# A change to a kernel

A Trainium2 kernel in Tile. Each change is traced through the code before it is run; then its result is given, and at the end why.

## The inputs

From the reference program:

~~~python
D_MODEL = 2048
BATCH = 1
SEQ = 1024
DEPTH = 1
D_MIX = D_MODEL
D_GMLP = D_MIX // 2
D_LRU = D_MIX - D_GMLP
CHUNK = 128
GMLP_HEAD_DIM = 128
N_GMLP_HEADS = D_GMLP // GMLP_HEAD_DIM
LRU_BLOCK = 128
N_LRU_BLOCKS = D_LRU // LRU_BLOCK
CONV_WIDTH = 4
LRU_C = 8.0
D_PLE = 256
EPS = 1e-6
D_IN_PROJ = 3 * D_GMLP + 2 * D_LRU
kernel_name = "hymba_gmlp_rglru_sandwich_ple"
_first_inputs = setup_inputs
_narrow_inputs = setup_inputs
~~~

The reference program's inputs, by name, type and shape:

~~~text
x: float32 [1, 1024, 2048]
p: float32 [1, 1, 1024, 256]
pre_g: float32 [1, 2048]
w_in: float32 [1, 2048, 5120]
gmlp_ln_g: float32 [1, 1024]
gmlp_ln_b: float32 [1, 1024]
gmlp_ws: float32 [1, 8, 128, 128]
gmlp_bs: float32 [1, 8, 128]
conv_w: float32 [1, 4, 1, 1024]
conv_b: float32 [1, 1024]
w_a: float32 [1, 8, 128, 128]
b_a: float32 [1, 8, 128]
w_x: float32 [1, 8, 128, 128]
b_x: float32 [1, 8, 128]
lam: float32 [1, 1024]
gmlp_out_g: float32 [1, 1024]
lru_out_g: float32 [1, 1024]
w_out: float32 [1, 2048, 2048]
post_g: float32 [1, 2048]
w_pe: float32 [1, 256, 2048]
w_pg: float32 [1, 2048, 2048]
~~~

## The kernel

This version passes the check below. Lines that stand in the diff are not repeated here, as marked.

~~~python
from contextlib import ExitStack
import concourse.bass as bass
import concourse.tile as tile
from concourse import mybir
from concourse.masks import make_identity
from concourse._compat import with_exitstack
F32 = mybir.dt.float32
F32R = mybir.dt.float32r
AF = mybir.ActivationFunctionType
ALU = mybir.AluOpType
P = 128
T = 1024
D = 2048
NK = D // P
# ... lines 15 to 20 stand in the diff
_n = 0
for _name, _w in _COLS:
    _OFF[_name] = _n
    _n += _w
NCOL = _n
@with_exitstack
def block_kernel(ctx: ExitStack, tc: tile.TileContext, xT, pT, w_z, w_v, w_o, w_g, w_e,
                 wsT, w_ax, cols, bs, outT):
    nc = tc.nc
# ... lines 30 to 139 stand in the diff
        nc.vector.reciprocal(out=z, in_=z)
        nc.vector.tensor_tensor(out=z, in0=z, in1=y, op=ALU.mult)
        nc.vector.tensor_tensor(out=z2, in0=z, in1=z, op=ALU.mult)
        nc.vector.memset(q, 1.0 / 19.0)
        for d in (17, 15, 13, 11, 9, 7, 5, 3, 1):
            nc.vector.tensor_tensor(out=q, in0=q, in1=z2, op=ALU.mult)
            nc.vector.tensor_scalar(out=q, in0=q, scalar1=1.0 / d, scalar2=None, op0=ALU.add)
        nc.vector.tensor_tensor(out=q, in0=q, in1=z, op=ALU.mult)
        nc.vector.tensor_scalar(out=z2, in0=lam, scalar1=-1.0, scalar2=0.0, op0=ALU.mult, op1=ALU.max)
# ... lines 149 to 244 stand in the diff
            for h in range(4 * n, 4 * n + 4):
# ... lines 246 to 389 stand in the diff
    from concourse.bass_utils import run_bass_kernel_spmd
    f = {k: np.asarray(v) for k, v in inputs.items()}
    def blocks(w):
        k, n = w.shape
        return w.reshape(k // P, P, n // P, P).transpose(2, 1, 0, 3).reshape(n // P, P, k)
    w_in = f["w_in"][0]
    wz = np.concatenate([w_in[:, :1024], w_in[:, 2048:]], axis=1)
    w_out = np.concatenate([f["w_out"][0][1024:], f["w_out"][0][:1024]], axis=0)
    cols = {
        "pre_g": f["pre_g"][0].reshape(16, P).T,
        "ln_g": f["gmlp_ln_g"][0].reshape(8, P).T,
        "ln_b": f["gmlp_ln_b"][0].reshape(8, P).T,
        "conv_w": f["conv_w"][0].reshape(4, 8, P).transpose(2, 1, 0).reshape(P, 32),
        "conv_b": f["conv_b"][0].reshape(8, P).T,
        "b_a": f["b_a"][0].T,
        "b_x": f["b_x"][0].T,
        "lam": f["lam"][0].reshape(8, P).T,
        "gmlp_out_g": f["gmlp_out_g"][0].reshape(8, P).T,
        "lru_out_g": f["lru_out_g"][0].reshape(8, P).T,
        "post_g": f["post_g"][0].reshape(16, P).T,
    }
    arrays = {
        "xT": f["x"][0].T.reshape(NK, P, T),
        "pT": f["p"][0, 0].T.reshape(2, P, T),
        "w_z": blocks(wz),
        "w_v": w_in[:, 1024:2048].reshape(NK, P, 2, 512).transpose(2, 0, 1, 3),
        "w_o": blocks(w_out),
# ... lines 417 to 428 stand in the diff
    with tile.TileContext(nc) as tc:
        block_kernel(tc, *args)
    r = run_bass_kernel_spmd(nc, [arrays], core_ids=[0])
    out = r.results[0]["outT"]
    return np.ascontiguousarray(out.reshape(D, T).T).reshape(1, T, D)
~~~

## The check

Each version is built for the chip and then run in the instruction-level simulator with its race detector on. The run must end, and the outputs must be finite and agree with the reference within bounds. A version can fail by a data race, a semaphore race, a deadlock, NaN or inf, wrong values, a read of memory that it has not written, or a refusal by the build. The simulator fills memory that was never written with NaN and refuses most reads of bytes that still belong to an earlier tile. Tile gives a tile its slot at its first write; tiles of one tag take their slots in the order in which the code first writes them, while other ready work may be reordered; a deadlock over slots is found when the kernel is built. The race detector takes semaphore waits and drains, with what follows from them, as order. Queue order serves between TensorE's matmuls and transposes, except in the row-tile case below; on another engine it does not order a compute instruction's write after an earlier compute instruction's read, whatever the distance. It also counts as data races, when nothing orders them, two engines on one PSUM bank and 32-partition quadrant, reads included; two matmuls from different row tiles of one tiling mode into one bank and quadrant; and two Pool instructions in which different Q7 cores both read or both write the same 16 partitions, the cores being counted from each operand's start partition. A wait on an engine's compute instruction covers its earlier compute instructions. Most reads of SBUF or PSUM bytes last written under another tensor's name are refused, padding included.

## Change 1, to the kernel above

~~~diff
--- before.py
+++ after.py
@@ -15,6 +15,8 @@
 NH = 8
 TH = 512
 EPS = 1e-6
+N_T4 = 15
+N_PE = 3
 _COLS = [("pre_g", 16), ("ln_g", 8), ("ln_b", 8), ("conv_w", 32), ("conv_b", 8), ("b_a", 8),
          ("b_x", 8), ("lam", 8), ("gmlp_out_g", 8), ("lru_out_g", 8), ("post_g", 16)]
 _OFF = {}
@@ -30,110 +32,127 @@
     cpool = ctx.enter_context(tc.tile_pool(name="const", bufs=1))
     apool = ctx.enter_context(tc.tile_pool(name="act", bufs=NK))
     wpool = ctx.enter_context(tc.tile_pool(name="wts", bufs=1))
+    tpool = ctx.enter_context(tc.tile_pool(name="t4", bufs=N_T4))
     zp = ctx.enter_context(tc.tile_pool(name="zp", bufs=3, space=bass.MemoryType.PSUM))
     gp = ctx.enter_context(tc.tile_pool(name="gp", bufs=2, space=bass.MemoryType.PSUM))
     dpool = ctx.enter_context(tc.tile_pool(name="spill", bufs=1, space=bass.MemoryType.DRAM))
-    y_d = [dpool.tile([P, T], F32, name=f"y_d{i}") for i in range(NK)]
-    m_d = [dpool.tile([P, T], F32, name=f"m_d{i}") for i in range(NH)]
+    y_d = [dpool.tile([P, T], F32, name=f"y_d{i}") for i in range(NH)]
     o_d = [dpool.tile([P, T], F32, name=f"o_d{i}") for i in range(NK)]
     cv = cpool.tile([P, NCOL], F32, name="cv")
-    ones = cpool.tile([P, P], F32, name="ones")
+    ones_r = cpool.tile([P, P], F32R, name="ones_r")
+    ones = ones_r.bitcast(F32)
     ident = cpool.tile([P, P], F32, name="ident")
     def col(name, i):
         o = _OFF[name] + i
         return cv[:, o:o + 1]
-    def load_w(src):
-        raw = wpool.tile([P, 512], F32, tag="raw", bufs=3, name="w_raw")
+    def t4(name, dtype=F32, shape=(P, T)):
+        return tpool.tile(list(shape), dtype, tag="t4", name=name)
+    HALF = [slice(0, TH), slice(TH, T)]
+    def split(hi, lo, src, scale=None):
+        if scale is None:
+            nc.scalar.activation(out=hi, in_=src, func=AF.Copy)
+            nc.vector.tensor_tensor(out=lo, in0=src, in1=hi.bitcast(F32), op=ALU.subtract)
+        else:
+            nc.scalar.activation(out=hi, in_=src, func=AF.Copy, scale=scale)
+            nc.vector.scalar_tensor_tensor(out=lo, in0=src, scalar=scale, in1=hi.bitcast(F32),
+                                           op0=ALU.mult, op1=ALU.subtract)
+    def load_w(src, n=512):
+        raw = wpool.tile([P, n], F32, tag="raw", bufs=3, name="w_raw")
         nc.sync.dma_start(out=raw, in_=src)
-        hl = wpool.tile([P, 2, 512], F32R, tag="hl", bufs=6, name="w_hl")
-        nc.scalar.activation(out=hl[:, 0], in_=raw, func=AF.Copy)
-        nc.vector.tensor_tensor(out=hl[:, 1], in0=raw, in1=hl[:, 0].bitcast(F32), op=ALU.subtract)
+        hl = wpool.tile([P, 2, n], F32R, tag="hl", bufs=6, name="w_hl")
+        split(hl[:, 0], hl[:, 1], raw)
         return hl
-    def split_act(src, scale, name):
-        a = apool.tile([P, 2, T], F32R, tag="act", name=name)
-        if scale is None:
-            nc.scalar.activation(out=a[:, 0], in_=src, func=AF.Copy)
-            nc.vector.tensor_tensor(out=a[:, 1], in0=src, in1=a[:, 0].bitcast(F32), op=ALU.subtract)
-        else:
-            nc.scalar.activation(out=a[:, 0], in_=src, func=AF.Copy, scale=scale)
-            nc.vector.scalar_tensor_tensor(out=a[:, 1], in0=src, scalar=scale,
-                                           in1=a[:, 0].bitcast(F32), op0=ALU.mult, op1=ALU.subtract)
-        return a
-    def mm6(ps, hl, j, a, first, last):
+    def act_tile(name):
+        return apool.tile([P, 2, T], F32R, tag="act", name=name)
+    def mms(ps, hl, j, a, first, last, halves=(0, 1)):
         wh, wl = hl[:, 0, j * P:(j + 1) * P], hl[:, 1, j * P:(j + 1) * P]
-        for h in range(2):
-            s = slice(h * TH, (h + 1) * TH)
-            nc.tensor.matmul(ps[:, s], lhsT=wh, rhs=a[:, 0, s], start=first, stop=False)
-        for h in range(2):
-            s = slice(h * TH, (h + 1) * TH)
-            nc.tensor.matmul(ps[:, s], lhsT=wh, rhs=a[:, 1, s], start=False, stop=False)
-        for h in range(2):
-            s = slice(h * TH, (h + 1) * TH)
-            nc.tensor.matmul(ps[:, s], lhsT=wl, rhs=a[:, 0, s], start=False, stop=last)
-    def block(w, b, acts, n=NK):
+        for n, (w, x) in enumerate(((wh, a[0]), (wh, a[1]), (wl, a[0]))):
+            for h in halves:
+                nc.tensor.matmul(ps[:, HALF[h]], lhsT=w, rhs=x[:, HALF[h]],
+                                 start=first and n == 0, stop=last and n == 2)
+    def hl_of(a):
+        return (a[:, 0], a[:, 1])
+    def block(w, b, acts, n=NK, by_half=None):
         ps = zp.tile([P, T], F32, tag="z", name="z")
-        for c in range(0, n, 4):
-            m = min(4, n - c)
-            hl = load_w(w[b][:, c * P:(c + m) * P]) if m == 4 else load_w2(w[b])
-            for j in range(m):
-                mm6(ps, hl, j, acts[c + j], c + j == 0, c + j == n - 1)
+        hls = []
+        for h in ((0, 1),) if by_half is None else ((0,), (1,)):
+            for k in range(n):
+                c = k // 4
+                if len(hls) == c:
+                    m = min(4, n - 4 * c) * P
+                    hls.append(load_w(w[b][:, 4 * c * P:4 * c * P + m], m))
+                mms(ps, hls[c], k % 4, hl_of(acts[k]), k == 0, k == n - 1, h)
+            if by_half is not None:
+                by_half(ps, h[0])
         return ps
-    def load_w2(src):
-        raw = wpool.tile([P, 256], F32, tag="raw", bufs=3, name="w_raw")
-        nc.sync.dma_start(out=raw, in_=src)
-        hl = wpool.tile([P, 2, 256], F32R, tag="hl", bufs=6, name="w_hl")
-        nc.scalar.activation(out=hl[:, 0], in_=raw, func=AF.Copy)
-        nc.vector.tensor_tensor(out=hl[:, 1], in0=raw, in1=hl[:, 0].bitcast(F32), op=ALU.subtract)
-        return hl
-    def group(wbs, get_act, hook=None):
+    def group(wbs, get_act, hook=None, staged=0):
         pss = [zp.tile([P, T], F32, tag="z", name="z") for _ in wbs]
-        acts = [get_act(0)]
+        acts = []
+        def need(k):
+            while len(acts) < min(NK, k + 1):
+                acts.append(get_act(len(acts)))
+        need(0)
         for c in range(0, NK, 4):
             hls = [load_w(w[b][:, c * P:(c + 4) * P]) for w, b in wbs]
-            for j in range(4):
-                while len(acts) < min(NK, c + j + 3):
-                    acts.append(get_act(len(acts)))
-                for ps, hl in zip(pss, hls):
-                    mm6(ps, hl, j, acts[c + j], c + j == 0, c + j == NK - 1)
-                if hook is not None:
-                    hook(c + j)
+            for halves in ((0,), (1,)) if c < staged else ((0, 1),):
+                for k in range(c, c + 4):
+                    need(k + 2)
+                    for ps, hl in zip(pss, hls):
+                        mms(ps, hl, k - c, hl_of(acts[k]), k == 0, k == NK - 1, halves)
+                    if hook is not None and halves[-1] == 1:
+                        hook(k)
         return pss, acts
-    def rsqrt_small(dst, src, pool, n):
-        s = pool.tile([P, n], F32, tag="rs_s", name="rs_s")
+    def rsqrt_small(dst, src, n):
+        s = cpool.tile([P, n], F32, tag=f"rs_s{n}", bufs=2, name="rs_s")
         nc.scalar.activation(out=s, in_=src, func=AF.Sqrt)
         nc.vector.reciprocal(out=dst, in_=s)
         nc.vector.tensor_tensor(out=s, in0=dst, in1=dst, op=ALU.mult)
         nc.vector.tensor_tensor(out=s, in0=s, in1=src, op=ALU.mult)
         nc.vector.tensor_scalar(out=s, in0=s, scalar1=-0.5, scalar2=1.5, op0=ALU.mult, op1=ALU.add)
         nc.vector.tensor_tensor(out=dst, in0=dst, in1=s, op=ALU.mult)
-    def rms_small(acc, n, dst):
+    def rms_small(accs, n, dst):
+        m = dst.shape[1]
         ps = gp.tile([P, TH], F32, tag="g", name="g")
-        for j in range(8):
-            nc.tensor.matmul(ps[:, j:j + 1], lhsT=acc[:, j * P:(j + 1) * P], rhs=ones[:, 0:1],
-                             start=True, stop=True)
-        v = cpool.tile([P, 8], F32, tag="rms_v", name="rms_v")
-        nc.vector.tensor_scalar(out=v, in0=ps[:, 0:8], scalar1=1.0 / n, scalar2=EPS,
+        for j in range(m):
+            for i, acc in enumerate(accs):
+                nc.tensor.matmul(ps[:, j:j + 1], lhsT=acc[:, j * P:(j + 1) * P], rhs=ones[:, 0:1],
+                                 start=i == 0, stop=i == len(accs) - 1)
+        v = cpool.tile([P, m], F32, tag=f"rms_v{m}", bufs=2, name="rms_v")
+        nc.vector.tensor_scalar(out=v, in0=ps[:, 0:m], scalar1=1.0 / n, scalar2=EPS,
                                 op0=ALU.mult, op1=ALU.add)
-        rsqrt_small(dst, v, cpool, 8)
-    def spread(src, dst, pool, tag="diag", bufs=1):
-        dg = pool.tile([P, 8, P], F32, tag=tag, bufs=bufs, name="diag")
-        nc.vector.tensor_tensor(out=dg, in0=ident.unsqueeze(1).broadcast_to([P, 8, P]),
-                                in1=src.unsqueeze(2).broadcast_to([P, 8, P]), op=ALU.mult)
+        rsqrt_small(dst, v, m)
+    def spread(src):
+        hi = cpool.tile([P, 4], F32R, tag="sp_hi", bufs=2, name="sp_hi")
+        lo = cpool.tile([P, 4], F32R, tag="sp_lo", bufs=2, name="sp_lo")
+        split(hi, lo, src)
+        dg = t4("diag", F32R, (P, 2, 4, P))
+        ps = gp.tile([P, TH], F32, tag="g", name="g")
+        for i, r in enumerate((hi, lo)):
+            nc.vector.tensor_tensor(out=dg[:, i], in0=ident.unsqueeze(1).broadcast_to([P, 4, P]),
+                                    in1=r.bitcast(F32).unsqueeze(2).broadcast_to([P, 4, P]), op=ALU.mult)
+            nc.tensor.matmul(ps, lhsT=ones_r, rhs=dg[:, i].rearrange("p a b -> p (a b)"),
+                             start=i == 0, stop=i == 1)
+        return ps
+    def spread_sb(src, name):
+        dst = t4(name)
         for h in range(2):
-            ps = gp.tile([P, TH], F32, tag="g", name="g")
-            nc.tensor.matmul(ps, lhsT=ones, rhs=dg[:, 4 * h:4 * h + 4, :], start=True, stop=True)
-            nc.scalar.activation(out=dst[:, h * TH:(h + 1) * TH], in_=ps, func=AF.Copy)
+            nc.scalar.activation(out=dst[:, HALF[h]], in_=spread(src[:, 4 * h:4 * h + 4]), func=AF.Copy)
+        return dst
+    def add_sq(acc, src, tmp, first):
+        if first:
+            nc.scalar.activation(out=acc, in_=src, func=AF.Square)
+        else:
+            nc.scalar.activation(out=tmp, in_=src, func=AF.Square)
+            nc.gpsimd.tensor_tensor(out=acc, in0=acc, in1=tmp, op=ALU.add)
     nc.scalar.dma_start(out=cv, in_=cols)
-    nc.vector.memset(ones, 1.0)
     make_identity(nc, ident)
-    lam = cv[:, _OFF["lam"]:_OFF["lam"] + 8]
+    nc.vector.tensor_scalar(out=ones_r, in0=ident, scalar1=0.0, scalar2=1.0, op0=ALU.mult, op1=ALU.add)
+    small = {n: cpool.tile([P, 8], F32, name=f"r_{n}") for n in ("x", "a", "b", "o")}
     cs = cpool.tile([P, 8], F32, name="cs")
     ncs = cpool.tile([P, 8], F32, name="ncs")
-    with tc.tile_pool(name="lamp", bufs=1) as lp:
-        y = lp.tile([P, 8], F32, name="lam_y")
-        z = lp.tile([P, 8], F32, name="lam_z")
-        z2 = lp.tile([P, 8], F32, name="lam_z2")
-        q = lp.tile([P, 8], F32, name="lam_q")
+    def softplus8():
+        lam = cv[:, _OFF["lam"]:_OFF["lam"] + 8]
+        y, z, z2, q = (cpool.tile([P, 8], F32, name=f"lam_{n}") for n in ("y", "z", "z2", "q"))
         nc.scalar.activation(out=y, in_=lam, func=AF.Abs)
         nc.scalar.activation(out=y, in_=y, func=AF.Exp, scale=-1.0)
         nc.vector.tensor_scalar(out=z, in0=y, scalar1=2.0, scalar2=None, op0=ALU.add)
@@ -149,96 +168,87 @@
         nc.vector.scalar_tensor_tensor(out=q, in0=q, scalar=2.0, in1=z2, op0=ALU.mult, op1=ALU.add)
         nc.vector.tensor_scalar(out=cs, in0=q, scalar1=8.0, scalar2=None, op0=ALU.mult)
         nc.vector.tensor_scalar(out=ncs, in0=q, scalar1=-8.0, scalar2=None, op0=ALU.mult)
-    small = {n: cpool.tile([P, 8], F32, name=f"r_{n}") for n in ("x", "a", "b", "o")}
-    rb = cpool.tile([P, T], F32, name="rb")
-    with tc.tile_pool(name="xs", bufs=1) as xs:
-        acc = xs.tile([P, T], F32, name="accx")
-        def get_x(k):
-            xr = xs.tile([P, T], F32, tag="xr", bufs=3, name="xr")
-            nc.sync.dma_start(out=xr, in_=xT[k])
-            a = split_act(xr, col("pre_g", k), "xa")
-            if k == 0:
-                nc.scalar.activation(out=acc, in_=xr, func=AF.Square)
-            else:
-                sq = xs.tile([P, T], F32, tag="sq", bufs=2, name="sq")
-                nc.scalar.activation(out=sq, in_=xr, func=AF.Square)
-                nc.gpsimd.tensor_tensor(out=acc, in0=acc, in1=sq, op=ALU.add)
-            return a
-        def x_norm(k):
-            if k == NK - 2:
-                rms_small(acc, D, small["x"])
-                spread(small["x"], rb, xs, tag="sq", bufs=2)
-        (z_xb0, z_gb0, z_xb1), xa = group([(w_z, 16), (w_z, 24), (w_z, 17)], get_x, x_norm)
-    with tc.tile_pool(name="lru", bufs=1) as lp:
-        acc = lp.tile([P, T], F32, name="accb")
-        wg_all = {}
-        def evac_xb(b, z):
-            xb = lp.tile([P, T + 3], F32, tag="xb", name="xb")
-            nc.vector.memset(xb[:, 0:3], 0.0)
-            nc.vector.tensor_tensor(out=xb[:, 3:], in0=z, in1=rb, op=ALU.mult)
-            xc = lp.tile([P, T], F32, tag="xc", name="xc")
-            cw = [col("conv_w", 4 * b + j) for j in range(4)]
-            nc.vector.tensor_scalar(out=xc, in0=xb[:, 3:], scalar1=cw[3], scalar2=col("conv_b", b),
-                                    op0=ALU.mult, op1=ALU.add)
-            for j in (2, 1, 0):
-                nc.vector.scalar_tensor_tensor(out=xc, in0=xb[:, j:j + T], scalar=cw[j], in1=xc,
-                                               op0=ALU.mult, op1=ALU.add)
-            return xc
-        def evac_gb(z):
-            g = lp.tile([P, T], F32, tag="gb", name="gb")
-            nc.vector.tensor_tensor(out=g, in0=z, in1=rb, op=ALU.mult)
-            return g
-        def lru(b, xc, g):
-            wg = lp.tile([P, 2, P], F32, tag="wg", bufs=2, name="wg")
-            nc.sync.dma_start(out=wg, in_=w_ax[b])
-            r = lp.tile([P, T], F32, tag="r", name="r")
-            i = lp.tile([P, T], F32, tag="i", name="i")
-            for n, (dst, bias) in enumerate(((r, "b_a"), (i, "b_x"))):
-                for h in range(2):
-                    s = slice(h * TH, (h + 1) * TH)
-                    ps = gp.tile([P, TH], F32, tag="g", name="g")
-                    nc.tensor.matmul(ps, lhsT=wg[:, n], rhs=xc[:, s], start=True, stop=True)
-                    nc.scalar.activation(out=dst[:, s], in_=ps, func=AF.Sigmoid, bias=col(bias, b))
-            th = lp.tile([P, T], F32, tag="th", name="th")
-            nc.scalar.activation(out=th, in_=r, func=AF.Tanh, scale=cs[:, b:b + 1])
-            nc.vector.tensor_tensor(out=i, in0=i, in1=xc, op=ALU.mult)
-            q = lp.tile([P, T], F32, tag="q", name="q")
-            nc.scalar.activation(out=q, in_=g, func=AF.Sigmoid)
-            nc.vector.tensor_tensor(out=g, in0=g, in1=q, op=ALU.mult)
-            nc.scalar.activation(out=r, in_=r, func=AF.Exp, scale=ncs[:, b:b + 1])
-            nc.scalar.activation(out=q, in_=r, func=AF.Square)
-            nc.vector.scalar_tensor_tensor(out=th, in0=q, scalar=1.0, in1=th, op0=ALU.add, op1=ALU.mult)
-            nc.scalar.activation(out=th, in_=th, func=AF.Sqrt)
-            nc.vector.memset(th[:, 0:1], 1.0)
-            nc.vector.tensor_tensor(out=i, in0=i, in1=th, op=ALU.mult)
-            nc.vector.tensor_tensor_scan(out=q, data0=r, data1=i, initial=0.0, op0=ALU.mult, op1=ALU.add)
-            nc.vector.tensor_tensor(out=q, in0=q, in1=g, op=ALU.mult)
-            nc.gpsimd.dma_start(out=y_d[b], in_=q)
-            if b == 0:
-                nc.scalar.activation(out=acc, in_=q, func=AF.Square)
-            else:
-                nc.scalar.activation(out=th, in_=q, func=AF.Square)
-                nc.gpsimd.tensor_tensor(out=acc, in0=acc, in1=th, op=ALU.add)
-        xc = evac_xb(0, z_xb0)
-        g = evac_gb(z_gb0)
-        z_xb = z_xb1
-        for b in range(NH):
-            if b > 0:
-                if b > 1:
-                    z_xb = block(w_z, 16 + b, xa)
-                z_gb = block(w_z, 24 + b, xa)
-                xc = evac_xb(b, z_xb)
-                g = evac_gb(z_gb)
-            lru(b, xc, g)
-        rms_small(acc, D // 2, small["b"])
-    with tc.tile_pool(name="vp", bufs=1) as vp:
-        ws = vp.tile([P, NH, P], F32, name="ws")
-        nc.sync.dma_start(out=ws, in_=wsT)
-        for h in range(NH):
-            nc.gpsimd.affine_select(out=ws[:, h], in_=ws[:, h], compare_op=ALU.is_ge, fill=0.0,
-                                    base=0, pattern=[[1, P]], channel_multiplier=-1)
-        mb = vp.tile([P, NH, P], F32, name="mb")
-        nc.sync.dma_start(out=mb, in_=bs.broadcast_to([P, NH * P]).rearrange("p (h t) -> p h t", h=NH))
+    accx = t4("accx")
+    rbs = []
+    def get_x(k):
+        xr = t4("xr")
+        nc.sync.dma_start(out=xr, in_=xT[k])
+        a = act_tile("xa")
+        split(a[:, 0], a[:, 1], xr, col("pre_g", k))
+        add_sq(accx, xr, xr, k == 0)
+        return a
+    def x_norm(k):
+        if k == 2:
+            softplus8()
+        if k == NK - 3:
+            rms_small([accx], D, small["x"])
+            rbs.append(spread_sb(small["x"], "rb"))
+    (z_xb0, z_gb0, z_xb1), xa = group([(w_z, 16), (w_z, 24), (w_z, 17)], get_x, x_norm)
+    rb = rbs[0]
+    accb = t4("accb")
+    def scaled(z, name):
+        t = t4(name)
+        nc.vector.tensor_tensor(out=t, in0=z, in1=rb, op=ALU.mult)
+        return t
+    def conv(b, xb):
+        xc = t4("xc")
+        cw = [col("conv_w", 4 * b + j) for j in range(4)]
+        nc.vector.tensor_scalar(out=xc, in0=xb, scalar1=cw[3], scalar2=col("conv_b", b),
+                                op0=ALU.mult, op1=ALU.add)
+        for j in (2, 1, 0):
+            n = 3 - j
+            nc.vector.scalar_tensor_tensor(out=xc[:, n:], in0=xb[:, :T - n], scalar=cw[j],
+                                           in1=xc[:, n:], op0=ALU.mult, op1=ALU.add)
+        return xc
+    def lru(b, xb, g):
+        wg = wpool.tile([P, 2 * P], F32, tag="raw", bufs=3, name="wg")
+        nc.sync.dma_start(out=wg, in_=w_ax[b])
+        wgs = cpool.tile([P, 2, 2 * P], F32R, tag="wgs", bufs=1, name="wgs")
+        split(wgs[:, 0], wgs[:, 1], wg)
+        xc = conv(b, xb)
+        xch, xcl = t4("xch", F32R), t4("xcl", F32R)
+        split(xch, xcl, xc)
+        r, i = t4("r"), t4("i")
+        for n, (dst, bias) in enumerate(((r, "b_a"), (i, "b_x"))):
+            wh, wl = wgs[:, 0, n * P:(n + 1) * P], wgs[:, 1, n * P:(n + 1) * P]
+            pss = [gp.tile([P, TH], F32, tag="g", name="g") for _ in HALF]
+            for m, (w, x) in enumerate(((wh, xch), (wh, xcl), (wl, xch))):
+                for ps, s in zip(pss, HALF):
+                    nc.tensor.matmul(ps, lhsT=w, rhs=x[:, s], start=m == 0, stop=m == 2)
+            for ps, s in zip(pss, HALF):
+                nc.scalar.activation(out=dst[:, s], in_=ps, func=AF.Sigmoid, bias=col(bias, b))
+        th = t4("th")
+        nc.scalar.activation(out=th, in_=r, func=AF.Tanh, scale=cs[:, b:b + 1])
+        nc.vector.tensor_tensor(out=i, in0=i, in1=xc, op=ALU.mult)
+        q = t4("q")
+        nc.scalar.activation(out=q, in_=g, func=AF.Sigmoid)
+        nc.vector.tensor_tensor(out=g, in0=g, in1=q, op=ALU.mult)
+        nc.scalar.activation(out=r, in_=r, func=AF.Exp, scale=ncs[:, b:b + 1])
+        nc.scalar.activation(out=q, in_=r, func=AF.Square)
+        nc.vector.scalar_tensor_tensor(out=th, in0=q, scalar=1.0, in1=th, op0=ALU.add, op1=ALU.mult)
+        nc.scalar.activation(out=th, in_=th, func=AF.Sqrt)
+        nc.vector.memset(th[:, 0:1], 1.0)
+        nc.vector.tensor_tensor(out=i, in0=i, in1=th, op=ALU.mult)
+        nc.vector.tensor_tensor_scan(out=q, data0=r, data1=i, initial=0.0, op0=ALU.mult, op1=ALU.add)
+        nc.vector.tensor_tensor(out=q, in0=q, in1=g, op=ALU.mult)
+        store.dma_start(out=y_d[b], in_=q)
+        add_sq(accb, q, th, b == 0)
+    store = nc.scalar
+    xb, g, xb1 = scaled(z_xb0, "xb"), scaled(z_gb0, "gb"), scaled(z_xb1, "xb")
+    lru(0, xb, g)
+    for b in range(1, NH):
+        xb = xb1 if b == 1 else scaled(block(w_z, 16 + b, xa), "xb")
+        g = scaled(block(w_z, 24 + b, xa), "gb")
+        lru(b, xb, g)
+    ws = t4("ws", shape=(P, NH, P))
+    nc.sync.dma_start(out=ws, in_=wsT)
+    for h in range(NH):
+        nc.gpsimd.affine_select(out=ws[:, h], in_=ws[:, h], compare_op=ALU.is_ge, fill=0.0,
+                                base=0, pattern=[[1, P]], channel_multiplier=-1)
+    mb = t4("mb", shape=(P, NH, P))
+    nc.sync.dma_start(out=mb, in_=bs.broadcast_to([P, NH * P]).rearrange("p (h t) -> p h t", h=NH))
+    ms = []
+    def mix_bias():
         for n in range(2):
             ps = gp.tile([P, TH], F32, tag="g", name="g")
             nc.tensor.matmul(ps, lhsT=ones, rhs=ws[:, 4 * n:4 * n + 4, :], start=True, stop=True)
@@ -246,144 +256,170 @@
                 o = (h - 4 * n) * P
                 nc.vector.scalar_tensor_tensor(out=mb[:, h], in0=ps[:, o:o + P], scalar=col("ln_b", h),
                                                in1=mb[:, h], op0=ALU.mult, op1=ALU.add)
-        for tq in range(2):
-            gv = vp.tile([P, 4, T], F32, tag="gv", bufs=1, name="gv")
-            st = vp.tile([P, 4, 2, 6], F32, tag="st", bufs=2, name="st")
-            for fh in range(2):
-                zz = [zp.tile([P, T], F32, tag="z", name="z") for _ in range(2)]
-                for k in range(NK):
-                    hl = load_w(w_v[fh, k])
-                    for j in range(4):
-                        t0 = (4 * tq + j) * P
-                        ps = zz[j // 2][:, (j % 2) * TH:(j % 2 + 1) * TH]
-                        xh, xl = xa[k][:, 0, t0:t0 + P], xa[k][:, 1, t0:t0 + P]
-                        nc.tensor.matmul(ps, lhsT=xh, rhs=hl[:, 0], start=k == 0, stop=False)
-                        nc.tensor.matmul(ps, lhsT=xh, rhs=hl[:, 1], start=False, stop=False)
-                        nc.tensor.matmul(ps, lhsT=xl, rhs=hl[:, 0], start=False, stop=k == NK - 1)
+    for tq in range(2):
+        gv = [t4("gv") for _ in range(4)]
+        st = cpool.tile([P, 4, 2, 6], F32, tag="st", bufs=1, name="st")
+        for fh in range(2):
+            zz = [zp.tile([P, T], F32, tag="z", name="z") for _ in range(2)]
+            for k in range(NK):
+                hl = load_w(w_v[fh, k])
                 for j in range(4):
-                    ps = zz[j // 2][:, (j % 2) * TH:(j % 2 + 1) * TH]
-                    dst = gv[:, j, fh * TH:(fh + 1) * TH]
-                    nc.scalar.activation(out=dst, in_=ps, func=AF.Gelu_apprx_tanh,
-                                         scale=small["x"][:, 4 * tq + j:4 * tq + j + 1])
-                    nc.vector.bn_stats(out=st[:, j, fh], in_=dst)
-            mv = vp.tile([P, 4, 2], F32, tag="mv", bufs=2, name="mv")
+                    t0 = (4 * tq + j) * P
+                    ps = zz[j // 2][:, HALF[j % 2]]
+                    xh, xl = xa[k][:, 0, t0:t0 + P], xa[k][:, 1, t0:t0 + P]
+                    nc.tensor.matmul(ps, lhsT=xh, rhs=hl[:, 0], start=k == 0, stop=False)
+                    nc.tensor.matmul(ps, lhsT=xh, rhs=hl[:, 1], start=False, stop=False)
+                    nc.tensor.matmul(ps, lhsT=xl, rhs=hl[:, 0], start=False, stop=k == NK - 1)
             for j in range(4):
-                nc.vector.bn_aggr(out=mv[:, j], in_=st[:, j].rearrange("p a b -> p (a b)"))
-            var = vp.tile([P, 4], F32, tag="var", bufs=2, name="var")
-            rv = vp.tile([P, 4], F32, tag="rv", bufs=2, name="rv")
-            nc.vector.tensor_scalar(out=var, in0=mv[:, :, 1], scalar1=EPS, scalar2=None, op0=ALU.add)
-            rsqrt_small(rv, var, vp, 4)
-            for j in range(4):
-                nc.vector.tensor_scalar(out=gv[:, j], in0=gv[:, j], scalar1=mv[:, j, 0:1],
-                                        scalar2=rv[:, j:j + 1], op0=ALU.subtract, op1=ALU.mult)
+                dst = gv[j][:, HALF[fh]]
+                nc.scalar.activation(out=dst, in_=zz[j // 2][:, HALF[j % 2]], func=AF.Gelu_apprx_tanh,
+                                     scale=small["x"][:, 4 * tq + j:4 * tq + j + 1])
+                nc.vector.bn_stats(out=st[:, j, fh], in_=dst)
+            if (tq, fh) == (0, 0):
+                rms_small([accb], D // 2, small["b"])
+                mix_bias()
+        mv = cpool.tile([P, 4, 2], F32, tag="mv", bufs=1, name="mv")
+        for j in range(4):
+            nc.vector.bn_aggr(out=mv[:, j], in_=st[:, j].rearrange("p a b -> p (a b)"))
+        var = cpool.tile([P, 4], F32, tag="var", bufs=1, name="var")
+        rv = cpool.tile([P, 4], F32, tag="rv", bufs=1, name="rv")
+        nc.vector.tensor_scalar(out=var, in0=mv[:, :, 1], scalar1=EPS, scalar2=None, op0=ALU.add)
+        rsqrt_small(rv, var, 4)
+        for j in range(4):
+            nc.vector.tensor_scalar(out=gv[j], in0=gv[j], scalar1=mv[:, j, 0:1],
+                                    scalar2=rv[:, j:j + 1], op0=ALU.subtract, op1=ALU.mult)
+        def mix(gv=gv, tq=tq):
             for h in range(NH):
+                if tq == 0:
+                    ms.append(t4("m"))
                 ps = gp.tile([P, TH], F32, tag="g", name="g")
                 for j in range(4):
-                    nc.tensor.matmul(ps[:, j * P:(j + 1) * P], lhsT=gv[:, j, h * P:(h + 1) * P],
+                    nc.tensor.matmul(ps[:, j * P:(j + 1) * P], lhsT=gv[j][:, h * P:(h + 1) * P],
                                      rhs=ws[:, h], start=True, stop=True)
-                m = vp.tile([P, 4, P], F32, tag="m", bufs=2, name="m")
                 nc.vector.scalar_tensor_tensor(
-                    out=m, in0=ps.rearrange("p (c t) -> p c t", c=4), scalar=col("ln_g", h),
+                    out=ms[h][:, HALF[tq]].rearrange("p (c t) -> p c t", c=4),
+                    in0=ps.rearrange("p (c t) -> p c t", c=4), scalar=col("ln_g", h),
                     in1=mb[:, h].unsqueeze(1).broadcast_to([P, 4, P]), op0=ALU.mult, op1=ALU.add)
-                nc.gpsimd.dma_start(out=m_d[h][:, tq * TH:(tq + 1) * TH],
-                                    in_=m.rearrange("p c t -> p (c t)"))
-    with tc.tile_pool(name="up", bufs=1) as up:
-        acc = up.tile([P, T], F32, tag="acc", name="acca")
-        for h in range(NH):
-            z_u = block(w_z, h, xa)
-            z_g = block(w_z, 8 + h, xa)
-            m = up.tile([P, T], F32, tag="ml", bufs=2, name="ml")
-            nc.sync.dma_start(out=m, in_=m_d[h])
-            u = up.tile([P, T], F32, tag="w2", bufs=4, name="u")
-            nc.vector.tensor_tensor(out=u, in0=z_u, in1=rb, op=ALU.mult)
-            nc.scalar.activation(out=u, in_=u, func=AF.Gelu_apprx_tanh)
-            nc.vector.tensor_tensor(out=m, in0=m, in1=u, op=ALU.mult)
-            g = up.tile([P, T], F32, tag="w2", bufs=4, name="ga")
-            nc.vector.tensor_tensor(out=g, in0=z_g, in1=rb, op=ALU.mult)
-            nc.scalar.activation(out=u, in_=g, func=AF.Sigmoid)
-            nc.vector.tensor_tensor(out=g, in0=g, in1=u, op=ALU.mult)
-            ya = up.tile([P, T], F32, tag="w2", bufs=4, name="ya")
-            nc.vector.tensor_tensor(out=ya, in0=m, in1=g, op=ALU.mult)
-            nc.gpsimd.dma_start(out=y_d[NH + h], in_=ya)
-            if h == 0:
-                nc.scalar.activation(out=acc, in_=ya, func=AF.Square)
-            else:
-                nc.scalar.activation(out=u, in_=ya, func=AF.Square)
-                nc.gpsimd.tensor_tensor(out=acc, in0=acc, in1=u, op=ALU.add)
-        sb = {n: up.tile([P, T], F32, name=f"s_{n}") for n in ("b", "a")}
-        spread(small["b"], sb["b"], up, tag="w2", bufs=4)
-        def get_y(k):
-            if k == NH:
-                rms_small(acc, D // 2, small["a"])
-                spread(small["a"], sb["a"], up, tag="w2", bufs=4)
-            yr = up.tile([P, T], F32, tag="ml", bufs=2, name="yr")
+        if tq == 0:
+            mix()
+    acca = None
+    for h in range(NH):
+        z_u = block(w_z, h, xa)
+        if h == 0:
+            mix()
+        u = scaled(z_u, "u")
+        nc.scalar.activation(out=u, in_=u, func=AF.Gelu_apprx_tanh)
+        nc.vector.tensor_tensor(out=ms[h], in0=ms[h], in1=u, op=ALU.mult)
+        g = scaled(block(w_z, 8 + h, xa), "ga")
+        nc.scalar.activation(out=u, in_=g, func=AF.Sigmoid)
+        nc.vector.tensor_tensor(out=g, in0=g, in1=u, op=ALU.mult)
+        nc.vector.tensor_tensor(out=ms[h], in0=ms[h], in1=g, op=ALU.mult)
+        if h == 0:
+            acca = t4("acca")
+        add_sq(acca, ms[h], u, h == 0)
+    s = [spread_sb(small["b"], "s_b"), None]
+    def get_y(k):
+        if k == NH:
+            rms_small([acca], D // 2, small["a"])
+            s[1] = spread_sb(small["a"], "s_a")
+        if k < NH:
+            yr = t4("yr")
             nc.sync.dma_start(out=yr, in_=y_d[k])
-            nc.vector.tensor_tensor(out=yr, in0=yr, in1=sb["b" if k < NH else "a"], op=ALU.mult)
-            g = col("lru_out_g", k) if k < NH else col("gmlp_out_g", k - NH)
-            return split_act(yr, g, "ya_hl")
-        acco = up.tile([P, T], F32, tag="acc", name="acco")
-        def evac_o(b, z):
-            o = up.tile([P, T], F32, tag="w2", bufs=4, name="o")
-            nc.vector.tensor_copy(out=o, in_=z)
-            nc.gpsimd.dma_start(out=o_d[b], in_=o)
-            if b == 0:
-                nc.scalar.activation(out=acco, in_=o, func=AF.Square)
-            else:
-                q = up.tile([P, T], F32, tag="w2", bufs=4, name="oq")
-                nc.scalar.activation(out=q, in_=o, func=AF.Square)
-                nc.gpsimd.tensor_tensor(out=acco, in0=acco, in1=q, op=ALU.add)
-        zs, ya = group([(w_o, 0), (w_o, 1), (w_o, 2)], get_y)
-        for b, z in enumerate(zs):
-            evac_o(b, z)
-        for b in range(3, NK):
-            evac_o(b, block(w_o, b, ya))
-    with tc.tile_pool(name="fin", bufs=1) as fp:
-        NPE = 3
-        pa = []
+        else:
+            yr = ms[k - NH]
+        nc.vector.tensor_tensor(out=yr, in0=yr, in1=s[k // NH], op=ALU.mult)
+        a = act_tile("ya")
+        split(a[:, 0], a[:, 1], yr, col("lru_out_g", k) if k < NH else col("gmlp_out_g", k - NH))
+        return a
+    acco = []
+    def evac_o(b, z):
+        o = t4("o")
+        nc.vector.tensor_copy(out=o, in_=z)
+        store.dma_start(out=o_d[b], in_=o)
+        if b == 0:
+            acco.append(t4("acco"))
+            add_sq(acco[0], o, None, True)
+        else:
+            add_sq(acco[0], o, t4("oq"), False)
+    zs, ya = group([(w_o, 0), (w_o, 1), (w_o, 2)], get_y)
+    for b, z in enumerate(zs):
+        evac_o(b, z)
+    for b in range(3, NK - 1):
+        evac_o(b, block(w_o, b, ya))
+    pa = []
+    for k in range(2):
+        pr = t4("pr")
+        nc.sync.dma_start(out=pr, in_=pT[k])
+        a = (t4("pah", F32R), t4("pal", F32R))
+        split(a[0], a[1], pr)
+        pa.append(a)
+    so = []
+    o_last = t4("o")
+    def last_half(ps, h):
+        q = t4("oq", shape=(P, TH))
+        nc.scalar.activation(out=q, in_=ps[:, HALF[h]], func=AF.Square)
+        nc.vector.tensor_copy(out=o_last[:, HALF[h]], in_=ps[:, HALF[h]])
+        dst = small["o"][:, 4 * h:4 * h + 4]
+        rms_small([acco[0][:, HALF[h]], q], D, dst)
+        so.append(spread(dst))
+    def block_e(b):
+        ps = zp.tile([P, T], F32, tag="z", name="z")
+        hl = load_w(w_e[b], 2 * P)
         for k in range(2):
-            pr = fp.tile([P, T], F32, tag="hr", bufs=2, name="pr")
-            nc.sync.dma_start(out=pr, in_=pT[k])
-            a = fp.tile([P, 2, T], F32R, tag="pa", bufs=2, name="pa")
-            nc.scalar.activation(out=a[:, 0], in_=pr, func=AF.Copy)
-            nc.vector.tensor_tensor(out=a[:, 1], in0=pr, in1=a[:, 0].bitcast(F32), op=ALU.subtract)
-            pa.append(a)
-        pe = []
-        so = rb
-        for b in range(NPE):
-            z = block(w_e, b, pa, n=2)
-            e = fp.tile([P, T], F32, tag="pe", bufs=NPE, name="pe")
-            nc.scalar.activation(out=e, in_=z, func=AF.Copy)
-            pe.append(e)
-            if b == 1:
-                rms_small(acco, D, small["o"])
-            if b == 2:
-                spread(small["o"], so, fp, tag="hr", bufs=2)
-        def get_h(k):
-            xr = fp.tile([P, T], F32, tag="hr", bufs=2, name="xr2")
-            nc.sync.dma_start(out=xr, in_=xT[k])
-            o = fp.tile([P, T], F32, tag="or", bufs=2, name="or_")
+            mms(ps, hl, k, pa[k], k == 0, k == 1)
+        return ps
+    block(w_o, NK - 1, ya, by_half=last_half)
+    pe = []
+    for b in range(N_PE):
+        z = block_e(b)
+        e = t4("pe")
+        nc.scalar.activation(out=e, in_=z, func=AF.Copy)
+        pe.append(e)
+    def get_h(k):
+        xr = t4("xr2")
+        nc.sync.dma_start(out=xr, in_=xT[k])
+        if k < NK - 1:
+            o = t4("or")
             nc.sync.dma_start(out=o, in_=o_d[k])
-            nc.vector.scalar_tensor_tensor(out=o, in0=o, scalar=col("post_g", k), in1=so,
-                                           op0=ALU.mult, op1=ALU.mult)
-            nc.gpsimd.tensor_tensor(out=xr, in0=xr, in1=o, op=ALU.add)
-            return split_act(xr, None, "ha")
-        ha = None
-        def finish(b, z, e):
-            s = fp.tile([P, T], F32, tag="hr", bufs=2, name="sg")
-            nc.scalar.activation(out=s, in_=z, func=AF.Sigmoid)
-            nc.vector.tensor_tensor(out=s, in0=s, in1=e, op=ALU.mult)
-            nc.vector.tensor_tensor(out=s, in0=s, in1=ha[b][:, 0].bitcast(F32), op=ALU.add)
-            nc.gpsimd.tensor_tensor(out=s, in0=s, in1=ha[b][:, 1].bitcast(F32), op=ALU.add)
-            nc.gpsimd.dma_start(out=outT[b], in_=s)
-        zs, ha = group([(w_g, 0), (w_g, 1), (w_g, 2)], get_h)
-        for b, z in enumerate(zs):
-            finish(b, z, pe[b])
-        for b in range(3, NK):
-            if b < NPE:
-                finish(b, block(w_g, b, ha), pe[b])
-            else:
-                e = block(w_e, b, pa, n=2)
-                finish(b, block(w_g, b, ha), e)
+        else:
+            o = o_last
+        a = act_tile("ha")
+        for h in range(2):
+            nc.vector.scalar_tensor_tensor(out=o[:, HALF[h]], in0=o[:, HALF[h]], scalar=col("post_g", k),
+                                           in1=so[h], op0=ALU.mult, op1=ALU.mult)
+        for c in HALF if k < 4 else (slice(0, T),):
+            eng = nc.vector if k < 2 else nc.gpsimd
+            eng.tensor_tensor(out=xr[:, c], in0=xr[:, c], in1=o[:, c], op=ALU.add)
+            split(a[:, 0, c], a[:, 1, c], xr[:, c])
+        return a
+    ha = []
+    def finish(b, z, e, cuts=(slice(0, T),)):
+        hs = t4("hs")
+        nc.gpsimd.tensor_tensor(out=hs, in0=ha[b][:, 0].bitcast(F32), in1=ha[b][:, 1].bitcast(F32), op=ALU.add)
+        sg = t4("sg")
+        for c in cuts:
+            nc.scalar.activation(out=sg[:, c], in_=z[:, c], func=AF.Sigmoid)
+            nc.vector.tensor_tensor(out=sg[:, c], in0=sg[:, c], in1=e[:, c], op=ALU.mult)
+            nc.vector.tensor_tensor(out=sg[:, c], in0=sg[:, c], in1=hs[:, c], op=ALU.add)
+            store.dma_start(out=outT[b][:, c], in_=sg[:, c])
+    zs, ha = group([(w_g, 0), (w_g, 1), (w_g, 2)], get_h, staged=4)
+    for b, z in enumerate(zs):
+        finish(b, z, pe[b])
+    for b in range(3, NK):
+        e = pe[b] if b < N_PE else block_e(b)
+        if b < NK - 1:
+            finish(b, block(w_g, b, ha), e)
+            continue
+        hs = t4("hs")
+        nc.gpsimd.tensor_tensor(out=hs, in0=ha[b][:, 0].bitcast(F32), in1=ha[b][:, 1].bitcast(F32), op=ALU.add)
+        sg = t4("sg")
+        def last_out(z, h, e=e, b=b, hs=hs, sg=sg):
+            c = HALF[h]
+            nc.scalar.activation(out=sg[:, c], in_=z[:, c], func=AF.Sigmoid)
+            nc.vector.tensor_tensor(out=sg[:, c], in0=sg[:, c], in1=e[:, c], op=ALU.mult)
+            nc.vector.tensor_tensor(out=sg[:, c], in0=sg[:, c], in1=hs[:, c], op=ALU.add)
+            nc.sync.dma_start(out=outT[b][:, c], in_=sg[:, c])
+        block(w_g, b, ha, by_half=last_out)
 def kernel(**inputs):
     import numpy as np
     import concourse.bacc as bacc
@@ -417,12 +453,12 @@
         "w_g": blocks(f["w_pg"][0]),
         "w_e": blocks(f["w_pe"][0]),
         "wsT": f["gmlp_ws"][0].transpose(2, 0, 1),
-        "w_ax": np.stack([f["w_a"][0], f["w_x"][0]], axis=2),
+        "w_ax": np.concatenate([f["w_a"][0], f["w_x"][0]], axis=2),
         "cols": np.concatenate([cols[n] for n, _ in _COLS], axis=1),
         "bs": f["gmlp_bs"][0].reshape(1, NH * P),
     }
     arrays = {k: np.ascontiguousarray(v) for k, v in arrays.items()}
-    nc = bacc.Bacc("TRN2", target_bir_lowering=False, num_devices=1)
+    nc = bacc.Bacc("TRN2", target_bir_lowering=False, num_devices=1, dynamic_dma_scratch_size=1024)
     args = [nc.dram_tensor(k, v.shape, mybir.dt.from_np(v.dtype), kind="ExternalInput").ap()
             for k, v in arrays.items()]
     args.append(nc.dram_tensor("outT", (NK, P, T), F32, kind="ExternalOutput").ap())
~~~

### Trace

1. Inventory, in diff order.
 - Constants: `N_T4 = 15`, `N_PE = 3`.
 - Pools: a shared tag "t4" of 4 KiB tiles. `y_d` shrinks to 8 and `m_d` goes. `ones_r` is F32R with an F32 view.
 - Helpers: `split`, `load_w(src, n)`, `mms` by halves, `block` with `by_half`, `group` with `staged`, `rms_small` over a list, `spread` in two F32R passes.
 - `softplus8` moves into the hook at k = 2, and the norm moves to k = 13.
 - LRU: unpadded conv and split gate weights in `wgs`.
 - Mixing: `ms` stays in SBUF; the second `mix` comes after the first `z_u`.
 - Output: block 15 is evacuated by halves; `so` stays in PSUM; `finish` uses `hs`.
 - Host: `w_ax` is concatenated, and the DMA scratch is 1024.

2. SBUF in bytes. `apool`: 16 × 8192 = 131072. `wpool`: raw 3 × 2048 + hl 6 × 4096 = 30720. t4: 15 × 4096 = 61440. Together 223232. Const: `cv` has 128 columns, 512; `ones_r` 512; `ident` 512; four `small` 128; `cs`, `ncs` 64; four lam tiles 128; `rs_s8`/`rs_s4` with two slots each, at 32-byte padding, 128; `rms_v` 128; `sp_hi`, `sp_lo` 128; `wgs` 2048; `st` 192; `mv`, `var`, `rv` 96. That is 4576. Sum 227808. The Trainium skill's SBUF page gives 224 KiB active, 229376; less the 1024 scratch leaves 228352. It fits by 544 bytes, assuming no further hidden reservation.

3. Does the small scratch starve a software DMA? All stores are now `store.dma_start` with `store = nc.scalar`, or `nc.sync`. No printed `nc.gpsimd.dma_start` remains, so no software descriptor ring is used by these lines.

4. PSUM: `zp` 3 × 2 banks + `gp` 2 = 8 banks. In `mms`, a half is one bank, started at `first and n == 0`. With halves (0,) then (1,), each bank gets its own start at k = 0 and its stop at k = 15. No foreign start falls in that bank.

5. `rms_small` with two accs: could one column's start spoil another? For j = 0, i = 0 starts and i = 1 adds. Only then does j = 1 start and clear the bank's bits. The data of column 0 stays, since first_mm clears bits and not data, and column 0 receives no further matmul. Sound.

6. Norm timing: at k = 13, `need(15)` has run, so `acts` holds 16 and `accx` has all 16 squares before `hook(13)`. `add_sq(accx, xr, xr, ...)` overwrites `xr` after both reads in `split`; Tile orders that write after those reads. At k = 0 only `acc` is written.

7. `spread`: `ident[p,q] * r[p,j]` fills both planes of `dg`, then an all-ones matmul gives r[q,j] in every partition, hi plus lo accumulating in one bank. Operands are F32R on both sides. `ones_r` is written from `ident * 0 + 1`, after `make_identity`, and `ident` is finite. The F32 view `ones` reads the same tile.

8. Conv: the old read was xb[t + j] with three zeros in front, that is z[t + j - 3]. The new one has n = 3 - j: j = 2 shifts by 1, j = 0 by 3, written to `xc[:, n:]`. The first columns receive no term, equal to adding zero. The element alignment of `in1` and `out` is identical. Correct.

9. Gate weights: concatenating two (8,128,128) arrays on axis 2 gives [128,256] per block, matching `wg`. n = 0 takes columns 0:128 (a), n = 1 takes 128:256 (x). Two gp tiles per n fill both slots; their Sigmoid reads release them before the next n. `cs` and `ncs` come from `softplus8` at k = 2, before `lru(0)`.

10. Do 15 t4 slots suffice?
 - LRU, b = 0: rb, xb, gb, xb1, xc, xch, xcl, r, i, th, q and accb make 12.
 - First `mix`: rb, ws, mb, four gv, eight m = 15. Is accb still held? `rms_small([accb], ...)` stands in (tq, fh) = (0, 0), earlier and independent of m, so it frees. Exactly 15.
 - tq = 1: the old four gv free after the first `mix`, and the new four bring 15 again. The m tiles already have slots, so the second `mix` writes `HALF[1]` without any new one.
 - `u = scaled(z_u, ...)` wants a slot while 15 are held. The second `mix` precedes it in code and needs none of its output, so gv, ws and mb free. `z_u` holds one z slot and `mix` uses only gp. No cycle.
 - Gating loop: rb, 8 ms, u, ga, acca = 12.

11. `get_y`: ms, acca, s_b, diag and yr are 12, with s_a and further yr within 15. At k = 8 all h have added to `acca`. `s[k // NH]` gives s[0] for 0..7 and s[1] for 8..15. `small["b"]` was written in tq 0. `y_d[0..7]` were all stored by `lru` and are the only ones read. `ya` needs slots of `xa`, whose last reader is the block of h = 7, not dependent on `ya`.

12. Last output block: in half 0, k = 0, 4, 8, 12 load four hl; half 1 has len(hls) = 4, so nothing reloads, and 4 ≤ 6. `last_half(ps, 0)` reads bank 0 of `ps` while matmuls write the other bank. `acco` holds b 0..14, and `q` adds block 15. `small["o"][:, 0:4]`, then 4:8, has m = 4.

13. Can `so` block gp? h = 0: rms takes A, spread takes B and keeps it. h = 1: rms takes A and frees it on reading. The spread needs a slot; a strict rotation would ask for B. The allocator takes slots from a free pool, so A serves. No later line requests gp, so holding both to the end of `get_h` is harmless. `get_h` reads `so[h]` on Vector with the other tensor input in SBUF; GpSimd touches only `xr` and `o`, both SBUF.

14. Tail slots: four pa, three pe, o_last = 8, leaving 7 for xr2/or, then hs/sg. `o_last` has both halves written before `get_h(15)`. `o_d[15]` is neither written nor read. `ha` takes slots after `ya` is done. With staged = 4, chunk 0 keeps three hl over both passes; `hook` is None.

15. Final blocks: e and z are two zp tiles of three. Vector reads `e` from PSUM with `sg` in SBUF, one PSUM input. `hs` = hi + lo is the same residual sum as before, associated differently by rounding only. The last block stores both halves by sync.

16. Forecast: no fault followed to a failure. The riskiest accesses are the full t4 pool at the first `mix`, closed by the early `rms_small([accb], ...)`, and the two held `so` banks, closed by free-pool allocation. The remaining doubt is the 544-byte space margin.

Verdict before the run: it passes the check (chance of passing: 80 in 100).

### Result

The version passed the check.

## Why change 1 passed

A near version deadlocked:

~~~text
DeadlockException: Deadlock detected!
Tile gv_3320 (needed by I-3602, InstActivation from kernel.py::276) is waiting for a slot of tag 't4' of pool 't4' (bufs=14); all of that tag's slots are held by gv_3317, gv_3318, gv_3319, m_3261, m_3268, m_3275, m_3282, m_3289, m_3296, m_3303, m_3310, mb_2641, rb_595, ws_2631.
Tile z_4074 (needed by I-4080, InstMatmult from kernel.py::71) is waiting for a slot of tag 'z' (without tag= or offset=, a tile's tag is its name) of pool 'zp' (bufs=3); all of that tag's slots are held by z_3323, z_3605, z_3905.
[cut]
~~~

From that version to this one:

~~~diff
--- before.py
+++ after.py
@@ -16,5 +16,5 @@
 TH = 512
 EPS = 1e-6
-N_T4 = 14
+N_T4 = 15
 N_PE = 3
 _COLS = [("pre_g", 16), ("ln_g", 8), ("ln_b", 8), ("conv_w", 32), ("conv_b", 8), ("b_a", 8),
@@ -40,6 +40,6 @@
     o_d = [dpool.tile([P, T], F32, name=f"o_d{i}") for i in range(NK)]
     cv = cpool.tile([P, NCOL], F32, name="cv")
-    ones = cpool.tile([P, P], F32, name="ones")
     ones_r = cpool.tile([P, P], F32R, name="ones_r")
+    ones = ones_r.bitcast(F32)
     ident = cpool.tile([P, P], F32, name="ident")
     def col(name, i):
@@ -146,7 +146,6 @@
             nc.gpsimd.tensor_tensor(out=acc, in0=acc, in1=tmp, op=ALU.add)
     nc.scalar.dma_start(out=cv, in_=cols)
-    nc.vector.memset(ones, 1.0)
-    nc.vector.tensor_copy(out=ones_r, in_=ones)
     make_identity(nc, ident)
+    nc.vector.tensor_scalar(out=ones_r, in0=ident, scalar1=0.0, scalar2=1.0, op0=ALU.mult, op1=ALU.add)
     small = {n: cpool.tile([P, 8], F32, name=f"r_{n}") for n in ("x", "a", "b", "o")}
     cs = cpool.tile([P, 8], F32, name="cs")
~~~

The tightest place is tag "t4" in the second pass of `for tq in range(2)`. `rb`, `ws`, `mb` and the eight `ms` tiles stay live there. The second `mix` still reads `ws` and `mb` and writes `HALF[1]` of each m, and the gating loop reads `rb` and every `ms[h]`. The four new `gv` tiles are all first written by the `fh = 0` Gelu activations, and the second `mix` reads them only after `fh = 1`. That makes 3 + 8 + 4 = 15, exactly `N_T4 = 15`.

The near version, with 14, shows this. Its holders are `gv_3317` to `gv_3319`, eight m, `mb_2641`, `rb_595` and `ws_2631`, and `gv_3320` waits at I-3602. The 'zp' pool then fills behind it, likely because the accumulator read by that activation cannot be released. The rule is a tag's slot count against tiles live together; it comes from the code and the message.

The extra slot costs 4096 bytes. `ones = ones_r.bitcast(F32)` gives back 512. By the printed tiles the sum is 227808, against 229376 less the scratch of 1024, so at most 544 bytes remain. With a separate `ones` at most 32 would remain, if any; whether that builds was not run. The new `ones_r` is computed from `ident` after `make_identity`, so both views read one written tile.

On a chip. No chip run of this version is shown, and a pass in the simulator leaves that open.

The trace in hindsight. Step 10 decided it, through its tq = 1 count of 15. Its first-mix count, "Exactly 15", is false: `ms[7]` is written only after the h = 7 matmuls, the last readers of the old `gv`, so the old four can be free by then. The peak there is 14: rb, ws, mb, four gv and seven m. The message agrees, since with 14 slots all eight m were placed.

Step 16 repeats this with "the full t4 pool at the first `mix`". The full pool is at the tq = 1 `gv`, and the early read of `accb` does not by itself secure it.

The byte sum in step 2 recounts to 227808. Its assumption of no hidden reservation and step 13's reuse of a freed gp slot were open; the pass shows that the build fits and that the two `so` tiles do not deadlock.

To carry over. When a change keeps intermediate tiles in one shared SBUF tag instead of spilling them, count the slots at each first write, releasing tiles after their last access, read or write, and include a later loop pass in which the earlier results are still live.
